# A change to a kernel

A Trainium2 kernel in raw Bass. Each change is traced through the code before it is run; then its result is given, and at the end why.

## The inputs

From the reference program:

~~~python
D_MODEL = 1024
BATCH = 1
SEQ = 256
DEPTH = 2
CHUNK = 64
N_A_LAYERS = DEPTH // 2
N_B_LAYERS = DEPTH - N_A_LAYERS
N_DENSE_FFN = (DEPTH + 1) // 2
N_MOE_FFN = DEPTH // 2
DEEPNORM_ALPHA = (2.0 * DEPTH) ** 0.25
DEEPNORM_BETA = (8.0 * DEPTH) ** -0.25
LN_EPS = 1e-5
RET_HEADS = 4
RET_QK_DIM = D_MODEL // RET_HEADS
RET_V_WIDTH = 2 * D_MODEL
RET_V_DIM = RET_V_WIDTH // RET_HEADS
RET_IN_WIDTH = 2 * D_MODEL + 2 * RET_V_WIDTH
ROPE_BASE = 10000.0
SB_HEADS = 16
SB_HEAD_DIM = D_MODEL // SB_HEADS
SB_QBLOCK = 128
D_FF = 2816
N_EXPERTS = 8
TOP_K = 2
D_EXPERT = 3584
D_MIX = D_MODEL
ATTN_WIDTH = D_MIX // 2
ATTN_HEAD_DIM = 64
ATTN_HEADS = ATTN_WIDTH // ATTN_HEAD_DIM
DILATED_PATTERNS = ((128, 1), (512, 4), (2048, 16))
ROPE_THETA = 10000.0
MLSTM_WIDTH = D_MIX - ATTN_WIDTH
MLSTM_HEADS = 4
MLSTM_HEAD_DIM = MLSTM_WIDTH // MLSTM_HEADS
MLSTM_CHUNK = 128
MLSTM_CONV = 5
PROJ_COLS = 3 * ATTN_WIDTH + 4 * MLSTM_WIDTH + 4 * MLSTM_HEADS
FFN_CONV = 3
def setup_inputs(seed=0):
    out = dict(first_inputs(seed))
    for name, value in second_inputs(seed + 1).items():
        if name != "x":
            out[name + "_2"] = value
    return out
def setup_inputs(seed=0):
    import zlib
    import numpy as np
    out = dict(_drawn_inputs(seed))
    spreads = {}
    factors = {'mlstm_conv_b_2': 2.986, 'mlstm_head_g_2': 2.669, 'ffn_post_g_2': 3.598}
    for name, (base, spread) in spreads.items():
        noise = np.random.default_rng([zlib.crc32(name.encode()), seed]).standard_normal(out[name].shape)
        drawn = base * np.exp(spread * noise) if base else spread * noise
        out[name] = __import__('jax').numpy.asarray(drawn.astype(out[name].dtype))
    for name, factor in factors.items():
        out[name] = (out[name] * factor).astype(out[name].dtype)
    return out
~~~

## The kernel

This version passes the check below. Parts that the changes do not touch are left out, as marked.

~~~python
from contextlib import ExitStack
import numpy as np
import concourse.bass as bass
from concourse import mybir
ACT_STEPS, VEC_STEPS = 5, 107
P = 128
D = 1024
S = 256
TB = S // P
KT = D // P
HALF = 512
F32 = mybir.dt.float32
# ... lines 13 to 20 left out
RET_H, RET_V = 4, 2048
SB_H = 16
# ... lines 23 to 50 left out
DECAY = RET_H * 3 * P
# ... lines 52 to 56 left out
FIRST_CHUNKS = 2 * RET_H + 4 * RET_V // HALF + len(RET_ROWS) + FT + len(FFN_ROWS) + 8 + 4 + len(MIX_ROWS)
FFN_CHUNK = 2 * RET_H + 4 * RET_V // HALF + len(RET_ROWS)
LAYER_FFN_CHUNK = FIRST_CHUNKS + EXPERTS * EXPERT_CHUNKS + 9 + 4 + 4 + len(MIX_ROWS)
MOE_SUMS = 4 + 4 + SB_H // 2 + 4 + EXPERTS // 2 * PAIR_TURN["sum"]
# ... lines 61 to 72 left out
        self.began, self.before, self.per_turn = self.index, self.skew, per_turn
# ... lines 74 to 103 left out
        self.vec_step = sem(tag + "vec_step")
        self.act_step = sem(tag + "act_step")
def program(nc, a, out):
    with ExitStack() as ctx:
# ... lines 108 to 121 left out
        x_tok = sb("x_tok", TB, D)
# ... lines 123 to 137 left out
        mean_var = sb("mean_var", 4, 2)
        std = sb("std", 8)
        rstd = sb("rstd", 8)
# ... lines 141 to 172 left out
        ret_decay = hflat[:, 0:DECAY].rearrange("p (h n) -> p h n", h=RET_H)
        ret_rope = hflat[:, DECAY:DECAY + 2 * S].rearrange("p (i t) -> p i t", i=2)
        ret_p = hflat[:, 2048:2048 + DECAY].rearrange("p (h n) -> p h n", h=RET_H)
# ... lines 176 to 215 left out
        var_ready = sem("var_ready")
# ... lines 217 to 220 left out
        x_ready = sem("x_ready")
# ... lines 222 to 249 left out
        def _(sp):
# ... lines 251 to 273 left out
            for b in range(TB):
                sp.dma_start(x_tok[:, b, :], a["x"][0, b * P:(b + 1) * P, :]).then_inc(x_in, 16)
            for h in range(2 * RET_H):
# ... lines 277 to 335 left out
            for b in range(TB):
                sp.wait_ge(x_ready, 4 * TB + LAYERS * 2 * TB - TB + b + 1)
                sp.dma_start(out[0, b * P:(b + 1) * P, :], x_tok[:, b, :]).then_inc(out_done, 16)
# ... lines 339 to 346 left out
        def _(pool):
# ... lines 348 to 360 left out
            def low_part(flow, count, i, j):
                pool.wait_ge(flow.high_ready, count)
                nc.gpsimd.tensor_tensor(w_low[:, j, SPLIT_AT:], ring[:, i, SPLIT_AT:],
                                        w_high[:, j, SPLIT_AT:].bitcast(F32), ALU.subtract).then_inc(flow.low_pool, 1)
            for k, (g, b_) in enumerate((("ln_mix_g", "ln_mix_b"), ("ln_ffn_g", "ln_ffn_b")) * 2):
# ... lines 366 to 368 left out
                if k >= 2:
                    pool.wait_ge(x_ready, TB * (k - 1))
# ... lines 371 to 382 left out
            pool.wait_ge(x_ready, TB * 4)
# ... lines 384 to 391 left out
        def _(pe):
# ... lines 393 to 485 left out
            def x_transposes():
                n["x"].more(TB)
                pe.wait_ge(x_ready, n["x"].value)
                transposes(lambda b, d: x_tok[:, b, d * P:(d + 1) * P], KT)
                all_taken()
            pe.wait_ge(x_in, 16 * (TB + 1))
            transposes(lambda b, d: x_tok[:, b, d * P:(d + 1) * P], KT)
            all_taken()
            for _ in range(2 * RET_H):
# ... lines 495 to 498 left out
            first = n["tile"].value
            for h in range(RET_H):
                q, k = headT[:, 2 * h:2 * h + 2, :], headT[:, KT + 2 * h:KT + 2 * h + 2, :]
                bank = open_tile()
                for c in range(2):
                    nc.tensor.matmul(bank[:, 0:S], k[:, c, 0:P], q[:, c, :], start=(c == 0), stop=(c == 1))
                for c in range(2):
                    last = nc.tensor.matmul(bank[:, S:S + P], k[:, c, P:S], q[:, c, P:S],
                                            start=(c == 0), stop=(c == 1))
                last.then_inc(flow.tile_ready, 1)
            for h in range(RET_H):
                pe.wait_ge(flow.tile_taken, first + h + 1)
                v = [ret_v[:, b, h * HALF:(h + 1) * HALF] for b in range(TB)]
                bank = open_tile()
                nc.tensor.matmul(bank[:], ret_p[:, h, 0:P], v[0], start=True, stop=True).then_inc(flow.tile_ready, 1)
                bank = open_tile()
                nc.tensor.matmul(bank[:], ret_p[:, h, P:S], v[0], start=True, stop=False)
                nc.tensor.matmul(bank[:], ret_p[:, h, S:S + P], v[1], start=False, stop=True).then_inc(flow.tile_ready, 1)
            n["og"].more(RET_H * TB)
            pe.wait_ge(og_ready, n["og"].value)
            transposes(lambda b, d: g_tok[:, b, d * P:(d + 1) * P], 2 * KT)
            all_taken()
            down(lambda k, b: headT[:, k, b * P:(b + 1) * P], RET_ROWS)
            x_transposes()
            first = n["tile"].value
            for j in range(FT):
                split_feature_tile(j % SPLITS)
            down(lambda k, b: hT[:, k, b * P:(b + 1) * P], FFN_ROWS,
                 lambda k: pe.wait_ge(flow.tile_taken, first + k + 1))
            x_transposes()
            pe.wait_ge(consts_in, CONSTS_IN)
            for _ in range(8):
                feature_tile()
            for _ in range(2):
                token_tiles()
            all_taken()
            opened = {}
            def sb_scores(h):
                po = (h % 2) * 64
                q, k = headT[po:po + 64, KT + h // 2, :], headT[po:po + 64, h // 2, :]
                opened[h] = bank = open_tile()
                nc.tensor.matmul(bank[:, 0:S], k[:, 0:P], q, start=True, stop=False, skip_group_check=True)
                nc.tensor.matmul(bank[:, S:S + P], k[:, P:S], q[:, P:S], start=False, stop=False,
                                 skip_group_check=True).then_inc(z_ready, 1)
            def sb_suffix(h):
                pe.wait_ge(keep_ready, n["keep"].next())
                bank, keep = opened[h], sb_keep[:, h % 4, :]
                nc.tensor.matmul(bank[:, 0:S], suffix[:, 0, :], keep[:, 0:S], start=False, stop=False,
                                 skip_group_check=True)
                nc.tensor.matmul(bank[:, P:S], suffix[:, 1, :], keep[:, S:S + P], start=False, stop=False,
                                 skip_group_check=True)
                nc.tensor.matmul(bank[:, S:S + P], suffix[:, 0, :], keep[:, S:S + P], start=False, stop=True,
                                 skip_group_check=True).then_inc(flow.tile_ready, 1)
            def sb_out(m):
                bank = open_sum()
                for i in range(2):
                    h = 2 * m + i
                    pe.wait_ge(w_ready, n["w"].next())
                    o, w = bank[64 * i:64 * i + 64, 0:S], sb_w[:, h % 4, :]
                    nc.tensor.matmul(o, sb_v[:, 0, h * 64:(h + 1) * 64], w[:, 0:S], start=True, stop=False)
# ... lines 559 to 571 stand in the diff
            bank = open_tile()
            for b in range(TB):
                for k in range(KT):
                    last = nc.tensor.matmul(bank[:, b * EXPERTS:(b + 1) * EXPERTS], xT[:, k, b * P:(b + 1) * P],
                                            router_w[:, k, :], start=(k == 0), stop=(k == KT - 1))
            last.then_inc(flow.tile_ready, 1)
            pe.wait_ge(chosen_ready, 1)
            bank = open_tile()
            nc.tensor.matmul(bank[:, 0:16], earlier[:], rank[:].rearrange("p b e -> p (b e)"), start=True, stop=True)
            nc.tensor.matmul(bank[:, 16:32], suffix[:, 1, :], rank[:].rearrange("p b e -> p (b e)"),
                             start=True, stop=True).then_inc(flow.tile_ready, 1)
            def gather(i):
                pe.wait_ge(flow.choice_ready, n["choice"].next())
                for half in range(2):
                    bank = open_tile()
                    for q in range(4):
                        f = 4 * half + q
                        for b in range(TB):
                            last = nc.tensor.matmul(bank[:, q * CAP:(q + 1) * CAP], x_tok[:, b, f * P:(f + 1) * P],
                                                    choice[:, i, b, :], start=(b == 0), stop=(b == TB - 1))
                    last.then_inc(flow.tile_ready, 1)
                bank = open_tile()
                for b in range(TB):
                    last = nc.tensor.transpose(bank[0:CAP, b * P:(b + 1) * P], choice[:, i, b, :], ident[:])
                last.then_inc(flow.tile_ready, 1)
            def mm3(o, x_parts, w_parts, cols, start, stop):
                (xh, xl), (wh, wl) = x_parts, [w[:, cols] for w in w_parts]
                mm(o, xh, wh, start=start, stop=False)
                nc.tensor.matmul(o, xh, wl, start=False, stop=False)
                return nc.tensor.matmul(o, xl, wh, start=False, stop=stop)
            def expert(i):
                hidden, turned = {}, {}
                chunks = iter(range(EXPERT_CHUNKS))
                all_taken()
                def turn_over(g):
                    pe.wait_ge(flow.tile_taken, hidden[g])
                    bank = open_tile()
                    for q in range(4):
                        last = nc.tensor.transpose(bank[:, q * CAP:(q + 1) * CAP], h_tok[0:CAP, g % 2, q * P:(q + 1) * P],
                                                   ident[0:CAP, 0:CAP])
                    last.then_inc(flow.tile_ready, 1)
                    turned[g] = n["tile"].value
                for g in range(EG):
                    for _ in range(2):
                        bank = open_tile()
                        for part in range(2):
                            w = split_slot(next(chunks) % SPLITS)
                            for kk in range(4):
                                k = 4 * part + kk
                                last = mm3(bank[0:CAP, :], (chosen_high[:, i, k, :], chosen_low[:, i, k, :]), w,
                                           slice(kk * HALF, (kk + 1) * HALF), k == 0, k == KT - 1)
                        last.then_inc(flow.tile_ready, 1)
                    hidden[g] = n["tile"].value
                    if g:
                        turn_over(g - 1)
                acc = open_sums(2)
                k = 0
                for kt in EXPERT_ROWS:
                    if k == 4 * (EG - 2):
                        turn_over(EG - 1)
# ... lines 632 to 789 left out
        def _(act):
# ... lines 791 to 793 left out
            def step(ins):
                ins.then_inc(flow.act_step, 1)
                act.wait_ge(flow.act_step, n["step"].next())
# ... lines 797 to 808 left out
            def layer_norm_roots():
                for b in range(TB):
                    act.wait_ge(var_ready, n["var"].next())
                    nc.scalar.activation(std[:, b:b + 1], mean_var[:, b, 1:2], ACT.Sqrt,
# ... lines 813 to 817 left out
                    act.wait_ge(flow.w_used, n["chunk"].value - SPLITS + 2)
                nc.scalar.activation(w_high[:, j % SPLITS, :], ring[:, i % SLOTS, :], ACT.Copy).then_inc(flow.high_ready, 1)
                pass_chunks(1)
            def pass_chunks(count):
                n["chunk"].more(count), n["land"].more(count)
            def high_tiles():
                for j in range(4):
                    bank = arrived()
                    nc.scalar.activation(x_high[:, 2 * j:2 * j + 2, :].rearrange("p k t -> p (k t)"), bank[:], ACT.Copy)\
                        .then_inc(flow.part_ready, 1)
            def silu_tiles(count):
                for j in range(count):
                    if j + 2 < count:
                        high_part(j + 2, j + 2 >= SPLITS)
                    bank = arrived()
                    act.wait_ge(flow.tile_taken, n["tile"].value - 2)
                    nc.scalar.activation(acted[:, j % 2, 0:S], bank[:, 0:S], ACT.Silu).then_inc(flow.acted_ready, 1)
            act.wait_ge(eps_set, 2)
            copy_tiles(pair(xT), 4)
            for _ in range(2 * RET_H):
                n["tile"].next()
            hand_over()
            copy_tiles(lambda j: ret_v[:, j % 2, (j // 2) * HALF:(j // 2 + 1) * HALF], 8)
            copy_tiles(lambda j: g_tok[:, j % 2, (j // 2) * HALF:(j // 2 + 1) * HALF], 8, ACT.Silu)
            for _ in range(RET_H):
                n["tile"].next()
            for g in range(RET_H * TB // 4):
                for i in range(4):
                    n["tile"].next()
                    act.wait_ge(var_ready, n["var"].next())
                    nc.scalar.activation(std[:, 4 + i:5 + i], mean_var[:, i, 1:2], ACT.Sqrt,
                                         bias=eps[:, 0:1]).then_inc(std_ready, 1)
            hand_over()
            copy_tiles(pair(headT), 8)
            n["sum"].next(), n["sum"].next(), n["sum"].next(), n["sum"].next()
            layer_norm_roots()
            pass_chunks(FFN_CHUNK)
            high_part(0, False), high_part(1, False)
            high_tiles()
            silu_tiles(FT)
            for _ in range(4):
                n["sum"].next()
            layer_norm_roots()
            hand_over()
            copy_tiles(pair(xT), 4)
            copy_tiles(pair(headT), 4)
            copy_tiles(lambda j: headT[:, KT + 2 * j:KT + 2 * j + 2, :].rearrange("p k t -> p (k t)"), 4,
                       scale=64 ** -0.5)
            copy_tiles(lambda j: sb_v[:, j % 2, (j // 2) * HALF:(j // 2 + 1) * HALF], 4)
            act.preload_act_table_set("natural_log_exp_and_others")
            def sb_log(h):
                act.wait_ge(abs_ready, n["abs"].next())
                e = sb_e[:, h % 4, :]
                step(nc.scalar.activation(e, sb_size[:, h % 4, :], ACT.Exp, scale=-1.0))
                nc.scalar.activation(e, e, ACT.Ln, bias=1.0).then_inc(log_ready, 1)
            def sb_exp(h):
                act.wait_ge(flow.tile_taken, n["tile"].next())
                nc.scalar.activation(sb_w[:, h % 4, :], sb_w[:, h % 4, :], ACT.Exp).then_inc(wexp_ready, 1)
            def sb_take(m):
# ... lines 877 to 890 stand in the diff
            hand_over()
            copy_tiles(pair(xT), 4)
            n["tile"].next()
            act.wait_ge(gexp_in, n["gexp"].next())
            nc.scalar.activation(gate[:].rearrange("p b e -> p (b e)"), gate[:].rearrange("p b e -> p (b e)"),
                                 ACT.Exp).then_inc(gexp_ready, 1)
            n["tile"].next()
            hand_over()
            def gathered(i):
                for j in range(2):
                    bank = arrived()
                    nc.scalar.activation(chosen_high[:, i, 4 * j:4 * j + 4, :].rearrange("p k j -> p (k j)"),
                                         bank[:, 0:4 * CAP], ACT.Copy).then_inc(flow.part_ready, 1)
                bank = arrived()
                act.wait_ge(flow.tile_taken, n["tile"].value - 1)
                nc.scalar.activation(choiceT[0:CAP, i, :, :].rearrange("p b t -> p (b t)"), bank[0:CAP, 0:S], ACT.Copy)\
                    .then_inc(flow.tile_taken, 1)
            def turned_over(g):
                bank = arrived()
                nc.scalar.activation(e_high[:, 4 * g:4 * g + 4, :].rearrange("p k j -> p (k j)"), bank[:, 0:4 * CAP],
                                     ACT.Copy).then_inc(flow.part_ready, 1)
            def expert(i):
                chunks = iter(range(EXPERT_CHUNKS))
                def next_high():
                    high_part(next(chunks), flow is main or n["chunk"].index >= SPLITS)
                for _ in range(3):
                    next_high()
                for g in range(EG):
                    next_high(), next_high()
                    bank = arrived()
                    act.wait_ge(flow.tile_taken, n["tile"].value - 1)
                    nc.scalar.activation(acted[0:CAP, g % 2, :], bank[0:CAP, :], ACT.Silu).then_inc(flow.tile_taken, 1)
                    next_high(), next_high()
                    n["tile"].next()
                    if g:
                        turned_over(g - 1)
                for _ in range(EXPERT_CHUNKS - 4 * EG - 4):
                    next_high()
                turned_over(EG - 1)
                next_high()
                if n["sum"].index:
                    act.wait_ge(flow.sum_taken, n["sum"].value)
                for h in range(2):
                    j = n["sum"].index % 4
                    act.wait_ge(flow.sum_ready, n["sum"].next())
                    nc.scalar.activation(rows_e[0:CAP, h * HALF:(h + 1) * HALF], sums[j][0:CAP, :], ACT.Copy)\
                        .then_inc(flow.sum_taken, 1)
                gathered(1 - i)
                n["sum"].more(4)
            pass_chunks(FIRST_CHUNKS - FFN_CHUNK - FT)
            gathered(0)
            with act.Fori(0, EXPERTS // 2) as turn:
                n.enter(turn, land=PAIR_TURN["chunk"], **PAIR_TURN)
                expert(0)
                expert(1)
            n.leave(EXPERTS // 2)
            act.wait_ge(most_ready, 1)
            with act.If(act.value_load(most[0:1, 0:1], min_val=0, max_val=S) > CAP):
                n_main, n, flow = n, Counts("tile", "sum", "chunk", land=Count(SLOTS, 16)), crowd
# ... lines 950 to 960 left out
            with act.Fori(0, LAYERS) as l:
                n.enter(l, land=LAYER_TURN["chunk"], x=4, var=5, lay=1, conv=8, forget=1,
                        rows=1, pin=AT_H, gtap=FT, h=FT, step=ACT_STEPS, **LAYER_TURN)
                def pre_norm_root(b):
                    act.wait_ge(x_ready, n["x"].next())
                    step(nc.scalar.activation(junk[:], x_tok[:, b, :], ACT.Square, accum_out=sq_tot[:, b:b + 1]))
# ... lines 967 to 975 left out
                def post_norm_roots():
                    for b in range(TB):
# ... lines 978 to 983 left out
                        act.wait_ge(var_ready, n["var"].next())
# ... lines 985 to 1034 left out
                act.wait_ge(var_ready, n["var"].next())
# ... lines 1036 to 1053 left out
                    for i in range(2):
                        f = i * FT + j
                        last = nc.scalar.activation(fconv[:, j % 2, i, :], bank[:, i * S:(i + 1) * S], ACT.Identity,
                                                    bias=parL[:, PAR_FTAP_B + f:PAR_FTAP_B + f + 1],
                                                    scale=parL[:, PAR_FTAP + 3 * f + 1:PAR_FTAP + 3 * f + 2])
                    last.then_inc(lin_ready, 1)
                def ffn_act(j):
                    act.wait_ge(gtap_ready, n["gtap"].next())
                    nc.scalar.activation(acted[:, j % 2, 0:S], fconv[:, j % 2, 0, :], ACT.Gelu_apprx_tanh)\
                        .then_inc(flow.acted_ready, 1)
                for s in range(FT + 1):
                    if s + 2 < FT:
                        high_part(s + 2, s + 2 >= SPLITS)
                    if s < FT:
                        if s >= 2:
                            act.wait_ge(h_ready, n["h"].next())
                        ffn_middle(s)
                    if s >= 1:
                        ffn_act(s - 1)
                n["h"].next(), n["h"].next()
                pass_chunks(len(LAYER_ROWS))
                post_norm_roots()
            n.leave(LAYERS)
        @block.vector
        def _(vec):
            n = Counts("tile", "sum", "step", "std", "acted", "log", "wexp", "square", "gexp",
                       "flog", "dexp", "lin", "rot", "chunk", "split", "part")
            flow = main
            tt, stt, ts = nc.vector.tensor_tensor, nc.vector.scalar_tensor_tensor, nc.vector.tensor_scalar
            def step(ins):
                ins.then_inc(flow.vec_step, 1)
                vec.wait_ge(flow.vec_step, n["step"].next())
            def arrived():
                i = n["tile"].index
                vec.wait_ge(flow.tile_ready, n["tile"].next())
                return tiles[i % 4]
            def arrived_sum():
                i = n["sum"].index
                vec.wait_ge(flow.sum_ready, n["sum"].next())
                return sums[i % 4]
            def hand_over():
                vec.wait_ge(flow.tile_taken, n["tile"].value)
            def skip(count):
                for _ in range(count):
                    n["tile"].next()
            def layer_norm(k, experts=False):
                for b in range(TB):
                    for h in range(2):
                        xs = x_tok[:, b, h * HALF:(h + 1) * HALF]
                        if experts:
                            step(stt(xs, xs, ALPHA, y_tok[:, b, h * HALF:(h + 1) * HALF], ALU.mult, ALU.add))
                        else:
                            bank = arrived_sum()
                            stt(xs, xs, ALPHA, bank[:], ALU.mult, ALU.add).then_inc(flow.sum_taken, 1)
                            vec.wait_ge(flow.sum_taken, n["sum"].value)
                        last = nc.vector.bn_stats(stats[:, b, h, :], xs)
                    step(last)
                    nc.vector.bn_aggr(mean_var[:, b, :], stats[:, b, :, :].rearrange("p h s -> p (h s)"))\
                        .then_inc(var_ready, 1)
# ... lines 1113 to 1125 stand in the diff
                vec.wait_ge(flow.high_ready, n["split"].next())
                tt(w_low[:, j, 0:SPLIT_AT], ring[:, i, 0:SPLIT_AT], w_high[:, j, 0:SPLIT_AT].bitcast(F32), ALU.subtract)\
                    .then_inc(flow.low_vec, 1)
            def low_tile(high, low, width):
                bank = arrived()
                vec.wait_ge(flow.part_ready, n["part"].next())
                tt(low.rearrange("p k j -> p (k j)"), bank[:, 0:width],
                   high.bitcast(F32).rearrange("p k j -> p (k j)"), ALU.subtract).then_inc(flow.tile_taken, 1)
            def gated_tiles(count):
                for j in range(count):
                    if j + 2 < count:
                        low_part(j + 2)
                    bank = arrived()
                    vec.wait_ge(flow.acted_ready, n["acted"].next())
                    tt(hT[:, j, :], acted[:, j % 2, 0:S], bank[:, S:2 * S], ALU.mult).then_inc(flow.tile_taken, 1)
            vec.wait_ge(consts_in, CONSTS_IN)
            skip(4)
            hand_over()
            cos = ret_rope[:, 0, :].unsqueeze(1).to_broadcast([P, 2, S])
            sin = ret_rope[:, 1, :].unsqueeze(1).to_broadcast([P, 2, S])
            for h in range(2 * RET_H):
                bank = arrived()[:].rearrange("p (i t) -> p i t", i=2)
                tt(ret_tmp[:, 0:2, :], bank, cos, ALU.mult)
                step(tt(ret_tmp[:, 2:4, :], bank, sin, ALU.mult))
                tt(headT[:, 2 * h, :], ret_tmp[:, 0, :], ret_tmp[:, 3, :], ALU.subtract)
                tt(headT[:, 2 * h + 1, :], ret_tmp[:, 2, :], ret_tmp[:, 1, :], ALU.add).then_inc(flow.tile_taken, 1)
                vec.wait_ge(flow.tile_taken, n["tile"].value)
            skip(16)
            hand_over()
            for h in range(RET_H):
                bank = arrived()
                tt(ret_p[:, h, :], bank[:, 0:3 * P], ret_decay[:, h, :], ALU.mult).then_inc(flow.tile_taken, 1)
            for g in range(RET_H * TB // 4):
                got = []
                for i in range(4):
                    bank = arrived()
                    got.append(bank)
                    step(nc.vector.bn_stats(stats[:, i, 0, :], bank[:]))
                    nc.vector.bn_aggr(mean_var[:, i, :], stats[:, i, 0, :]).then_inc(var_ready, 1)
                for i in range(4):
                    h, b = (4 * g + i) // TB, i % TB
                    o = ret_tmp[:, (i % 2) * 2:(i % 2) * 2 + 2, :].rearrange("p i t -> p (i t)")
                    gs = g_tok[:, b, h * HALF:(h + 1) * HALF]
                    vec.wait_ge(std_ready, n["std"].next())
                    step(nc.vector.reciprocal(rstd[:, i:i + 1], std[:, 4 + i:5 + i]))
                    ts(o, got[i][:], mean_var[:, i, 0:1], rstd[:, i:i + 1], ALU.subtract, ALU.mult)\
                        .then_inc(flow.tile_taken, 1)
                    vec.wait_ge(flow.tile_taken, n["tile"].value - 3 + i)
                    tt(gs, gs, o, ALU.mult).then_inc(og_ready, 1)
            skip(8)
            layer_norm(0)
            n["chunk"].more(FFN_CHUNK)
            low_part(0), low_part(1)
            for j in range(4):
                low_tile(x_high[:, 2 * j:2 * j + 2, :], x_low[:, 2 * j:2 * j + 2, :], HALF)
            gated_tiles(FT)
            layer_norm(1)
            skip(4)
            skip(8 + 4)
            hand_over()
            mask2 = earlier[:].unsqueeze(1).to_broadcast([P, 2, P])
            zs = {}
            def edge(t):
                return t.rearrange("p (i n) -> p i n", i=3)[:, 0:3:2, :]
            def sb_abs(h):
                zs[h] = bank = tiles[(first + h) % 4]
                vec.wait_ge(z_ready, h + 1)
                size = sb_size[:, h % 4, :]
                step(ts(size, bank[:, 0:384], 0.0, None, ALU.min))
                stt(size, bank[:, 0:384], 0.0, size, ALU.max, ALU.subtract).then_inc(abs_ready, 1)
            def sb_soft(h):
                keep = sb_keep[:, h % 4, :]
                vec.wait_ge(log_ready, n["log"].next())
                step(stt(keep, zs[h][:, 0:384], 0.0, sb_e[:, h % 4, :], ALU.max, ALU.add))
                tt(edge(keep), edge(keep), mask2, ALU.mult).then_inc(keep_ready, 1)
            def sb_bound(h):
                bank = arrived()
                ts(sb_w[:, h % 4, :], bank[:, 0:384], 0.0, None, ALU.min).then_inc(flow.tile_taken, 1)
            def sb_mask(h):
                vec.wait_ge(wexp_ready, n["wexp"].next())
# ... lines 1206 to 1220 stand in the diff
            skip(4)
            hand_over()
            bank = arrived()
            nc.vector.tensor_copy(logits[:].rearrange("p b e -> p (b e)"), bank[:, 0:TB * EXPERTS]).then_inc(flow.tile_taken, 1)
            vec.wait_ge(flow.tile_taken, n["tile"].value)
            for e in range(EXPERTS):
                rival = logits[:, :, e:e + 1]
                tt(beaten[:, :, 0:e + 1, e], logits[:, :, 0:e + 1], rival.to_broadcast([P, TB, e + 1]), ALU.is_lt)
                if e < EXPERTS - 1:
                    tt(beaten[:, :, e + 1:, e], logits[:, :, e + 1:],
                       rival.to_broadcast([P, TB, EXPERTS - 1 - e]), ALU.is_le)
            step(nc.vector.tensor_reduce(top[:, :, 0], logits[:], AX.X, ALU.max))
            step(nc.vector.tensor_reduce(rank[:], beaten[:], AX.X, ALU.add))
            ts(rank[:], rank[:], float(2), None, ALU.is_lt).then_inc(chosen_ready, 1)
            tt(gate[:], logits[:], top[:, :, 0:1].to_broadcast([P, TB, EXPERTS]), ALU.subtract).then_inc(gexp_in, 1)
            nc.vector.memset(y_tok[:].rearrange("p b n -> p (b n)"), 0.0)
            vec.wait_ge(gexp_ready, n["gexp"].next())
            step(tt(gate[:], gate[:], rank[:], ALU.mult))
            step(nc.vector.tensor_reduce(top[:, :, 1], gate[:], AX.X, ALU.add))
            step(nc.vector.reciprocal(top[:, :, 1], top[:, :, 1]))
            step(tt(gate[:], gate[:], top[:, :, 1:2].to_broadcast([P, TB, EXPERTS]), ALU.mult))
            nc.vector.memset(route[:, :, :, PASSES * EXPERTS], 0.0)
            for again in range(PASSES):
                of = slice(again * EXPERTS, (again + 1) * EXPERTS)
                nc.vector.tensor_copy(route[:, 0, :, of], rank[:])
                nc.vector.tensor_copy(route[:, 2, :, of], gate[:])
            bank = arrived()
            nc.vector.tensor_copy(logits[:].rearrange("p b e -> p (b e)"), bank[:, 16:32])
            place = route[:, 1, :, 0:EXPERTS]
            step(nc.vector.tensor_copy(place, bank[:, 0:16].rearrange("p (b e) -> p b e", b=TB)))
            tt(place[:, 1, :], place[:, 1, :], logits[:, 0, :], ALU.subtract)
            step(tt(logits[:, 0, :], logits[:, 0, :], logits[:, 1, :], ALU.add))
            for again in range(1, PASSES):
                ts(route[:, 1, :, again * EXPERTS:(again + 1) * EXPERTS], place, float(again * CAP), None, ALU.subtract)
            step(nc.vector.tensor_reduce(top[:, 0:1, 0], logits[:, 0, :], AX.X, ALU.min))
            ts(most[:], top[:, 0:1, 0], -1.0, None, ALU.mult).then_inc(most_ready, 1)
            nc.vector.tensor_copy(logits[:, 0, 0:1], bank[:, 0:1]).then_inc(flow.tile_taken, 1)
            vec.wait_ge(flow.tile_taken, n["tile"].value)
            def choose(v, i):
                step(nc.vector.tensor_copy(route_e[:, i, :], route[:, :, :, bass.ds(v, 1)].rearrange("p r b e -> p (r b e)")))
                for b in range(TB):
                    last = ts(choice[:, i, b, :], places[:], route_e[:, i, TB + b:TB + b + 1],
                              route_e[:, i, b:b + 1], ALU.is_equal, ALU.mult)
                last.then_inc(flow.choice_ready, 1)
            def gathered(i):
                for j in range(2):
                    low_tile(chosen_high[:, i, 4 * j:4 * j + 4, :], chosen_low[:, i, 4 * j:4 * j + 4, :], 4 * CAP)
                skip(1)
            def turned_over(g):
                low_tile(e_high[:, 4 * g:4 * g + 4, :], e_low[:, 4 * g:4 * g + 4, :], 4 * CAP)
            def expert(v, i):
                chunks = iter(range(EXPERT_CHUNKS))
                for _ in range(3):
                    low_part(next(chunks))
                for g in range(EG):
                    for _ in range(4):
                        low_part(next(chunks))
                    n["tile"].next()
                    vec.wait_ge(flow.tile_taken, n["tile"].value)
                    bank = arrived()
                    tt(h_tok[0:CAP, g % 2, :], acted[0:CAP, g % 2, :], bank[0:CAP, :], ALU.mult).then_inc(flow.tile_taken, 1)
# ... lines 1282 to 1291 left out
                for b in range(TB):
                    for h in range(2):
                        bank = arrived_sum()
                        ys = y_tok[:, b, h * HALF:(h + 1) * HALF]
                        stt(ys, bank[:], route_e[:, i, 2 * TB + b:2 * TB + b + 1], ys, ALU.mult, ALU.add)\
# ... lines 1297 to 1313 left out
            with vec.Fori(0, LAYERS) as l:
# ... lines 1315 to 1326 left out
                def pre_norm():
                    for b in range(TB):
                        vec.wait_ge(std_ready, n["std"].next())
                        step(nc.vector.reciprocal(rstd[:, b:b + 1], std[:, b:b + 1]))
                        ts(y_tok[:, b, :], x_tok[:, b, :], rstd[:, b:b + 1], None, ALU.mult).then_inc(tok_ready, 1)
                def post_norm(at):
                    for b in range(TB):
# ... lines 1334 to 1337 left out
                        nc.vector.tensor_reduce(sq_tot[:, b:b + 1], sq_sum[:, b, :], AX.X, ALU.add).then_inc(var_ready, 1)
                        vec.wait_ge(std_ready, n["std"].next())
                        step(nc.vector.reciprocal(rstd[:, b:b + 1], std[:, b:b + 1]))
                        for h in range(2):
                            stt(y_tok[:, b, h * HALF:(h + 1) * HALF], got[h][:], rstd[:, b:b + 1],
                                layer_gain(at + h * HALF, HALF), ALU.mult, ALU.mult).then_inc(flow.sum_taken, 1)
                        vec.wait_ge(flow.sum_taken, n["sum"].value)
                        tt(x_tok[:, b, :], x_tok[:, b, :], y_tok[:, b, :], ALU.add).then_inc(x_ready, 1)
# ... lines 1346 to 1350 left out
                for i in range(2):
                    for b in range(TB):
                        bank = arrived()[:].rearrange("p (h c n) -> p h c n", h=AT_H, c=2)
                        dst = rot[:, i, b, :].rearrange("p (h c n) -> p h c n", h=AT_H, c=2)
                        for t in range(2):
                            tr = rope[:, b, t, :].unsqueeze(1).to_broadcast([P, AT_H, AT_D // 2])
                            for c in range(2):
                                last = tt(rot_tmp[:, t, :, c, :], bank[:, :, c, :], tr, ALU.mult)
                        last.then_inc(flow.tile_taken, 1)
                        vec.wait_ge(flow.tile_taken, n["tile"].value)
                        tt(dst[:, :, 0, :], rot_tmp[:, 0, :, 0, :], rot_tmp[:, 1, :, 1, :], ALU.subtract)
                        last = tt(dst[:, :, 1, :], rot_tmp[:, 0, :, 1, :], rot_tmp[:, 1, :, 0, :], ALU.add)
# ... lines 1363 to 1367 left out
                for j in range(4):
                    vec.wait_ge(flow.tile_taken, n["tile"].next())
                    for t in range(ML_TAPS):
                        for f in (2 * j, 2 * j + 1):
                            w = parL[:, PAR_TAP + f * ML_TAPS + t:PAR_TAP + f * ML_TAPS + t + 1]
                            if t == 0:
                                last = ts(ml_qk[:, f, :], conv[:, f, 0:S], w, None, ALU.mult)
                            else:
                                last = stt(ml_qk[:, f, :], conv[:, f, t:t + S], w, ml_qk[:, f, :], ALU.mult, ALU.add)
# ... lines 1377 to 1383 left out
                for kind, dst in ((0, li), (1, lf)):
                    bank = arrived()
                    for d in range(2):
                        last = ts(dst[:, d, :], bank[0:ML_H, d * S:(d + 1) * S],
                                  gate_biasL[0:ML_H, 2 * d + kind:2 * d + kind + 1], None, ALU.add)
                    last.then_inc(flow.tile_taken, 1)
                vec.wait_ge(flow.tile_taken, n["tile"].value)
                stt(tmp, lf, -1.0, lf, ALU.mult, ALU.min).then_inc(forget_in, 1)
                vec.wait_ge(forget_log, n["flog"].next())
                step(stt(lf, lf, 0.0, tmp, ALU.min, ALU.subtract))
                scan = nc.vector.tensor_tensor_scan
                one = ones_row[0:ML_H, :]
                scan(tmp[:, 0, :], one, lf[:, 0, :], 0.0, ALU.mult, ALU.add)
                step(scan(tmp[:, 1, ::-1], one, lf[:, 1, ::-1], 0.0, ALU.mult, ALU.add))
                step(tt(lw, li, tmp, ALU.subtract))
                scan(mx[:, 0, :], lw[:, 0, :], lw[:, 0, :], 0.0, ALU.max, ALU.max)
                step(scan(mx[:, 1, ::-1], lw[:, 1, ::-1], lw[:, 1, ::-1], 0.0, ALU.max, ALU.max))
                stt(tmp, tmp, -1.0, mx, ALU.mult, ALU.subtract).then_inc(rows_ready, 1)
                skip(4)
                hand_over()
                def at_mask(h):
                    bank = arrived()
                    p = at_p[h % 2]
                    stt(p.rearrange("p b s -> p (b s)"), bank[:], AT_D ** -0.5,
                        reach[:].rearrange("p b s -> p (b s)"), ALU.mult, ALU.add).then_inc(flow.tile_taken, 1)
                    vec.wait_ge(flow.tile_taken, n["tile"].value)
                    step(nc.vector.tensor_reduce(neg_max[:, h % 2, :], p, AX.X, ALU.max))
                    ts(neg_max[:, h % 2, :], neg_max[:, h % 2, :], -1.0, None, ALU.mult).then_inc(p_in, 1)
                def at_weight(h):
                    bank = arrived()
                    tt(at_pT[h % 2].rearrange("p b t -> p (b t)"), bank[:], windows[:].rearrange("p b t -> p (b t)"),
                       ALU.mult).then_inc(flow.tile_taken, 1)
                def at_norm(h):
                    got = arrived_sum()[:, 0:TB * VA].rearrange("p (b d) -> p b d", b=TB)
                    step(nc.vector.reciprocal(den[:, 2 + h % 2, :], got[:, :, AT_D]))
                    for b in range(TB):
                        last = ts(o_tok[:, b, h * AT_D:(h + 1) * AT_D], got[:, b, 0:AT_D], den[:, 2 + h % 2, b:b + 1], None, ALU.mult)
# ... lines 1421 to 1432 left out
                def ml_decay(h):
                    bank = arrived()
                    e = ml_e[h % 2]
                    for d in range(2):
                        for kb in range(TB):
                            last = ts(e[:, d, kb, :], bank[:, d * S:(d + 1) * S], ml_col[:, 0, d, kb, h:h + 1], 0.0,
                                      ALU.add, ALU.min)
# ... lines 1440 to 1442 left out
                    step(tt(flat, flat, ml_mask[:].rearrange("p d s t -> p (d s t)"), ALU.mult))
                    bank = arrived()
                    both = e.rearrange("p d s t -> p d (s t)")
                    tt(both, both, bank[:].unsqueeze(1).to_broadcast([P, 2, HALF]), ALU.mult).then_inc(flow.tile_taken, 1)
                def ml_norm(h):
                    for d in range(2):
                        got = arrived_sum()[:, 0:TB * VM].rearrange("p (b d) -> p b d", b=TB)
                        step(nc.vector.tensor_copy(den[:, d, :], got[:, :, ML_D]))
                        step(stt(den[:, d, :], den[:, d, :], -1.0, den[:, d, :], ALU.mult, ALU.max))
                        step(tt(den[:, d, :], den[:, d, :], ml_col[:, 1, d, :, h], ALU.max))
                        step(nc.vector.reciprocal(den[:, d, :], den[:, d, :]))
                        for b in range(TB):
                            o = o_tok[:, b, AT_W + h * ML_D:AT_W + (h + 1) * ML_D]
                            if d == 0:
                                last = ts(o, got[:, b, 0:ML_D], den[:, d, b:b + 1], None, ALU.mult)
                            else:
                                last = stt(o, got[:, b, 0:ML_D], den[:, d, b:b + 1], o, ALU.mult, ALU.add)
# ... lines 1460 to 1468 left out
                step(tt(sq, hm, hm, ALU.mult))
                nc.vector.tensor_reduce(sq_tot[:].rearrange("p (b h) -> p b h", b=TB),
                                        sq.rearrange("p b (h d) -> p b h d", h=ML_H), AX.X, ALU.add).then_inc(var_ready, 1)
                vec.wait_ge(gains_in, 16 * 3 * LAYERS)
                for b in range(TB):
                    last = tt(ml_o[:, b, :], ml_o[:, b, :], layer_gain(2 * D, ML_W), ALU.mult)
                vec.wait_ge(std_ready, n["std"].next())
                step(nc.vector.reciprocal(rstd[:], std[:]))
                for b in range(TB):
                    last = tt(hm[:, b, :].rearrange("p (h d) -> p h d", h=ML_H),
                              hm[:, b, :].rearrange("p (h d) -> p h d", h=ML_H),
                              rstd[:, b * ML_H:(b + 1) * ML_H].unsqueeze(2).to_broadcast([P, ML_H, ML_D]), ALU.mult)
                step(last)
                tt(hm, hm, ml_o, ALU.mult).then_inc(mixed_ready, 1)
# ... lines 1483 to 1487 left out
                for j in range(4):
                    bank = arrived()
                    vec.wait_ge(flow.part_ready, n["part"].next())
                    for i in range(2):
                        f = 2 * j + i
                        last = stt(x_low[:, f, :], bank[:, i * S:(i + 1) * S], parL[:, PAR_FFN_G + f:PAR_FFN_G + f + 1],
                                   x_high[:, f, :].bitcast(F32), ALU.mult, ALU.subtract)
                    last.then_inc(flow.tile_taken, 1)
                def ffn_taps(j):
# ... lines 1497 to 1499 left out
                    for i in range(2):
                        w = PAR_FTAP + FF_TAPS * (i * FT + j)
                        last = stt(c[:, i, 1:S], bank[:, i * S:i * S + S - 1], parL[:, w:w + 1], c[:, i, 1:S],
                                   ALU.mult, ALU.add)
                    step(last)
                    for i in range(2):
                        w = PAR_FTAP + FF_TAPS * (i * FT + j) + 2
                        last = stt(c[:, i, 0:S - 1], bank[:, i * S + 1:(i + 1) * S], parL[:, w:w + 1], c[:, i, 0:S - 1],
                                   ALU.mult, ALU.add)
                        last.then_inc(gtap_ready if i == 0 else flow.tile_taken, 1)
                    taken[j] = n["tile"].value
                def ffn_mul(j):
                    vec.wait_ge(flow.acted_ready, n["acted"].next())
                    vec.wait_ge(flow.tile_taken, taken[j])
                    tt(hT[:, j, :], acted[:, j % 2, 0:S], fconv[:, j % 2, 1, :], ALU.mult).then_inc(h_ready, 1)
# ... lines 1515 to 1525 left out
def constants():
# ... lines 1527 to 1538 left out
    ang = angles(D // RET_H, 10000.0).T
# ... lines 1540 to 1549 left out
    gamma = 1.0 - 2.0 ** (-5.0 - np.arange(RET_H))
    full = np.where(si.T // CHUNK <= ti.T // CHUNK, gamma[:, None, None] ** np.abs(ti.T - si.T), 0.0)
    full = full * (D // RET_H) ** -0.5
# ... lines 1553 to 1607 left out
~~~

## The check

Each version is built for the chip and then run in the instruction-level simulator with its race detector on. The run must end, and the outputs must be finite and agree with the reference within bounds. A version can fail by a data race, a semaphore race, a deadlock, NaN or inf, wrong values, a read of memory that it has not written, or a refusal by the build. The simulator fills memory that was never written with NaN and refuses most reads of bytes that still belong to an earlier tile.

## Change 1, to the kernel above

~~~diff
--- before.py
+++ after.py
@@ -559,13 +559,13 @@
                     last = nc.tensor.matmul(o[:, P:S], sb_v[:, 1, h * 64:(h + 1) * 64], w[:, S:S + P],
                                             start=False, stop=True)
                 last.then_inc(flow.sum_ready, 1)
-            for s in range(SB_H + 3):
+            for s in range(SB_H + 5):
                 if s < SB_H:
                     sb_scores(s)
-                if 1 <= s <= SB_H:
-                    sb_suffix(s - 1)
-                if s >= 4 and s % 2 == 0:
-                    sb_out((s - 4) // 2)
+                if s >= 6 and s % 2 == 0:
+                    sb_out((s - 6) // 2)
+                if 2 <= s <= SB_H + 1:
+                    sb_suffix(s - 2)
             pe.wait_ge(flow.sum_taken, n["sum"].value)
             down(lambda k, b: xT[:, k, b * P:(b + 1) * P], MIX_ROWS)
             x_transposes()
@@ -877,14 +877,13 @@
                 i = n["sum"].index
                 act.wait_ge(flow.sum_ready, n["sum"].next())
                 nc.scalar.activation(xT[:, m, :], sums[i % 4][:, 0:S], ACT.Copy).then_inc(flow.sum_taken, 1)
-            for s in range(SB_H + 2):
+            for s in range(SB_H + 6):
                 if s < SB_H:
                     sb_log(s)
-                if s >= 2:
-                    sb_exp(s - 2)
-                if s >= 5 and s % 2 == 1:
-                    sb_take((s - 5) // 2)
-            sb_take(SB_H // 2 - 1)
+                if 3 <= s <= SB_H + 2:
+                    sb_exp(s - 3)
+                if s >= 7 and s % 2 == 1:
+                    sb_take((s - 7) // 2)
             for _ in range(4):
                 n["sum"].next()
             layer_norm_roots()
@@ -1113,13 +1112,16 @@
                 vec.wait_ge(gain_in[k % 2], 32 * (k // 2 + 1))
                 g = gain[:, (k % 2) * 2 * D:(k % 2) * 2 * D + D]
                 shift = gain[:, (k % 2) * 2 * D + D:(k % 2) * 2 * D + 2 * D]
+                vec.wait_ge(var_ready, RET_H * TB + TB * (k + 1))
+                for b in range(TB):
+                    xs = x_tok[:, b, :]
+                    last = stt(xs, xs, mean_var[:, b, 0:1], g, ALU.subtract, ALU.mult)
+                step(last)
                 for b in range(TB):
                     xs = x_tok[:, b, :]
                     vec.wait_ge(std_ready, n["std"].next())
                     step(nc.vector.reciprocal(rstd[:, b:b + 1], std[:, b:b + 1]))
-                    step(ts(xs, xs, mean_var[:, b, 0:1], rstd[:, b:b + 1], ALU.subtract, ALU.mult))
-                    step(tt(xs, xs, g, ALU.mult))
-                    tt(xs, xs, shift, ALU.add).then_inc(x_ready, 1)
+                    stt(xs, xs, rstd[:, b:b + 1], shift, ALU.mult, ALU.add).then_inc(x_ready, 1)
             def low_part(j):
                 i, j = n["chunk"].index % SLOTS, j % SPLITS
                 n["chunk"].next()
@@ -1206,15 +1208,15 @@
                 w = sb_w[:, h % 4, :]
                 tt(edge(w), edge(w), mask2, ALU.mult).then_inc(w_ready, 1)
             first = n["tile"].index
-            for s in range(SB_H + 3):
+            for s in range(SB_H + 4):
                 if s < SB_H:
                     sb_abs(s)
                 if 1 <= s <= SB_H:
                     sb_soft(s - 1)
-                if 2 <= s <= SB_H + 1:
-                    sb_bound(s - 2)
-                if s >= 3:
-                    sb_mask(s - 3)
+                if 3 <= s <= SB_H + 2:
+                    sb_bound(s - 3)
+                if s >= 4:
+                    sb_mask(s - 4)
             for _ in range(SB_H // 2):
                 n["sum"].next()
             layer_norm(2)
~~~

### Trace

1. The hunks in order.
 - PE loop: 21 trips instead of 19. `sb_suffix` lags the scores by 2 instead of 1, `sb_out(m)` runs at trip 2m+6 instead of 2m+4, and now stands before the suffix. Touches `tiles`, `sums`, `sb_keep`, `sb_w`, `keep_ready`, `w_ready`.
 - ACT loop: 22 trips. `sb_exp` lags by 3, `sb_take(m)` runs at trip 2m+7, and the tail call after the loop is gone. Touches `sb_w`, `xT`, `sum_taken`.
 - `layer_norm`: adds a wait on `var_ready`, then `(x-mean)*g` for both blocks with one `step`, then `*rstd + shift`. Touches `x_tok`, `gain`, `mean_var`, `rstd`, `vec_step`, `x_ready`.
 - Vector loop: 20 trips. `sb_bound` lags by 3, `sb_mask` by 4.

2. Trip counts. On PE, scores cover 0..15, suffix `2 <= s <= 17` gives heads 0..15, and out at s=6,8,..,20 gives m=0..7. On ACT, exp at s=3..18 gives 0..15, and take at s=7,9,..,21 gives m=0..7, so the removed `sb_take(SB_H // 2 - 1)` is now trip 21. On Vector, bound at 3..18 and mask at 4..19 both give 0..15. Totals of `tile`, `sum`, `keep`, `w` and `wexp` are unchanged, and each is consumed in head order.

3. Does the longer lag overrun the four tile banks? `sb_scores(4)` reuses bank of head 0, so it needs `sb_bound(0)`. That is Vector trip 3, fed by `sb_suffix(0)` at PE trip 2. The body of `open_tile` is left out. Could its threshold be stricter than the fourth previous tile? The retention group on Vector calls `arrived()` for four tiles before its first `tile_taken` increment, so PE must be able to open a fourth tile with three untaken. The threshold is therefore no stricter than index-3, which means head s-4 here. For scores(s), bound(s-4) is at Vector trip s-1, before `sb_abs(s)`. No cycle arises there.

4. Cycle test over the whole ring, middle trip s=10.
 - PE: scores(10) needs bound(6), Vector trip 9. Out(2) needs masks 4 and 5, Vector trips 8 and 9. Suffix(8) needs keep of 8, Vector trip 9.
 - Vector trip 9: abs(9) needs scores(9), PE trip 9; soft(8) needs log(8), ACT trip 8; bound(6) needs suffix(6), PE trip 8; mask(5) needs exp(5), ACT trip 8.
 - ACT trip 8: log(8) needs abs(8); exp(5) needs bound(5), Vector trip 8.
 - Vector trip 8: bound(5) needs suffix(5), PE trip 7.
 Every dependence goes to an earlier trip or to an earlier place in the same trip. At the first out, s=6, masks 0 and 1 are Vector trips 4 and 5. At the last, s=20, mask(15) is Vector trip 19, after exp(15) at ACT trip 18. ACT trip 21 then takes m=7. This closes without deadlock.

5. `sb_w` has four slots, `h % 4`. Bound(h) overwrites the slot that out read for head h-4. For h=4, out(0) is at PE trip 6 and suffix(4) is also at PE trip 6. Is the read finished when bound(4) writes? Within the trip `sb_out` now comes first, and bound(4) waits for `tile_ready` from the last matmul of suffix(4). The Trainium skill's TensorE page states that matmuls start and complete in program order, so that increment follows the reads. For h=5, out(0) is at trip 6 and suffix(5) at trip 7. For h=14, head 10 belongs to m=5 at trip 16, and suffix(14) is trip 16, after it. The swap of the two calls is enough for even heads, and head 14 needs it. The exp in place on ACT waits on `tile_taken` of its head, and mask waits on `wexp_ready`, so the slot has one user at a time.

6. `sb_keep`: soft(h) at Vector trip h+1 overwrites what suffix(h-4) read. Vector waited for that suffix's `tile_ready` in bound(h-4) at trip h-1. For h=4 this is bound(0) at trip 3, soft(4) at trip 5. Closed.

7. `sb_size`: abs(h) overwrites what log(h-4) read; soft(h-2) at trip h-1 waited for a later `log_ready`. `sb_e`: log(h) on ACT overwrites what soft(h-4) read at Vector trip h-3, whose `stt` is stepped, and ACT waits for `abs_ready` of head h, issued after it. Closed.

8. PSUM bank conflicts. PE suffix(h) writes the bank of head h only after `keep_ready` for h, whose predecessor `step(stt(keep, zs[h]...))` finished the last Vector read of scores. Bound(h) reads only after suffix(h). At PE trip 10 the open banks are heads 10, 9, 8 and 7, which are four different banks. A `start=True` clears only its own bank, so the partial sums of heads 8 and 9 keep their bits. The `sums` banks rotate separately: out(4) at PE trip 14 reuses the bank taken at ACT trip 7.

9. After the loop PE waits `sum_taken` to the full value before `down` reads `xT`; take(7) writes `xT[:, 7, :]` with that increment. Closed.

10. The constant in `vec.wait_ge(var_ready, RET_H * TB + TB * (k + 1))`. Retention increments `var_ready` in 2 groups of 4, giving 8 = 4*2. Layer norm k=0 adds 2 and the wait asks 10; k=1 has 12 and asks 12; k=2 has 14 and asks 14; a fourth call with k=3 would have 16 and ask 16. The calls 0, 1 and 2 are printed; the experts' call is left out. `var_ready` of the later LAYERS loop comes afterwards. The increments come from Vector itself, in order, and the wait is at their exact total, so both `bn_aggr` results are in place.

11. `x_tok` hazards. The first `stt` rewrites `x_tok` in place before ACT's roots finish. ACT reads only `mean_var[:, b, 1:2]`, not `x_tok`. The `bn_stats` reads were passed by `step(last)`. The two new `stt` share one step on the second; the PSUM page of the Trainium skill gives Vector as a strict FIFO, so b=0 is finished before b=1's completion. The second pass reads `xs` only after that step. PE reads after `x_ready`, still one increment per block on the final write.

12. `rstd` and `gain`. `rstd[:, b]` is stepped before the `stt` that uses it. The unstepped `stt` for b=0 reads column 0 while the next reciprocal writes column 1, so the bytes differ. Gain is read after `gain_in`; the pool engine refills slot k%2 after `x_ready` reaches TB*(k-1), for k=2 the value 2, which the last shift read sets. The earlier read of `g` was already stepped.

13. Operand legality: `stt` takes two SBUF tensors and a `[P, 1]` scalar, all starting at partition 0, so neither the mismatched-quadrant hang nor the PSUM input limit applies. No buffer grows. Are step totals hard coded? `layer_norm` now steps 3 fewer times per call, but `n["step"].next()` follows it, and `VEC_STEPS` belongs to the LAYERS turn, whose printed body does not call `layer_norm`.

14. Values: `((x-m)*g)*rstd + shift` equals the old expression up to rounding. A nearly tied top-2 choice could flip from rounding, but nothing printed indicates one.

15. Weighing. No fault was found. The riskiest access is the write of `sb_w` in bound(h) for even h against out's read of head h-4; it is closed by `sb_out` standing ahead of `sb_suffix` in the same trip, together with `tile_ready` on the suffix's last matmul. Remaining risk lies in the unseen fourth norm call and in rounding. The forecast is a pass.

Verdict before the run: it passes the check (chance of passing: 91 in 100).

### Result

The version passed the check.

## Why change 1 passed

A near version failed with a data race:

~~~text
RaceCondition: Single-core race (core 0)
READ(mean_var) without proper synchronization with prior op WRITE(mean_var) which is DVE instruction #86, but this READ is only synchronized with DVE instructions through #85.
Prior Instruction I-12975 : DVE BNStatsAggregate wait:S[vec_step]>=26 out=[dt.float32@mean_var_set+2:[[8, 128], [1, 2]]] in=[dt.float32@stats_set+12:[[48, 128], [1, 12]]]  update:S[var_ready]++1
Current Instruction I-12977 : DVE TensorCopy wait:S[gain_in0]>=32 out=[dt.float32@mean_var_set+4:[[8, 128], [2, 2]]] in=[dt.float32@mean_var_set:[[8, 128], [2, 2]]]  update:S[vec_step]++1
Prior Instruction Traceback:
  File 
~~~

From that version to this one:

~~~diff
--- before.py
+++ after.py
@@ -1113,9 +1113,9 @@
                 g = gain[:, (k % 2) * 2 * D:(k % 2) * 2 * D + D]
                 shift = gain[:, (k % 2) * 2 * D + D:(k % 2) * 2 * D + 2 * D]
+                vec.wait_ge(var_ready, RET_H * TB + TB * (k + 1))
                 for b in range(TB):
-                    if b == 0:
-                        step(nc.vector.tensor_copy(mean_var[:, 2:4, 0], mean_var[:, 0:2, 0]))
                     xs = x_tok[:, b, :]
-                    step(stt(xs, xs, mean_var[:, 2 + b, 0:1], g, ALU.subtract, ALU.mult))
+                    last = stt(xs, xs, mean_var[:, b, 0:1], g, ALU.subtract, ALU.mult)
+                step(last)
                 for b in range(TB):
                     xs = x_tok[:, b, :]
~~~

The weak place is the read of `mean_var[:, b, 0:1]` in `layer_norm`. `bn_aggr` signals only `var_ready`, never `vec_step`. In the kernel before the change the first reader stood after `vec.wait_ge(std_ready, ...)`, and ACT issues that root only after its own wait on `var_ready`, so the wait covered the aggregate. The change moves the mean subtraction ahead of `std_ready` and loses that cover.

`vec.wait_ge(var_ready, RET_H * TB + TB * (k + 1))` restores it. The counts are exact: 8 increments from retention, then 2 per norm, so 10, 12 and 14 for the printed calls k = 0, 1, 2.

The near version lacks this line. Its `tensor_copy` of `mean_var[:, 0:2, 0]` waits only on `gain_in0`. The message names that pair: I-12975 writes `mean_var` and updates `var_ready`, and I-12977 reads it while synchronized only through DVE #85, one short of #86. That version also put its copied means in `mean_var[:, 2:4, 0]`; the passing version drops the copy and reads `mean_var` directly.

The deciding rule, that Vector's own order does not cover its read after write, comes from the message. The Trainium skill's VectorE page agrees: DRAIN does not make such a read safe, and a semaphore does.

On a chip. No chip run of this version is shown, and a pass in the simulator leaves that open.

The trace in hindsight. The forecast was right. Step 10 decided it: it counted `var_ready` to 10, 12 and 14 and found the wait at the exact total, with both `bn_aggr` results in place. Step 10 did not name the removed protection, the earlier `std_ready` wait, and step 15 ranked `sb_w` as riskiest, where the near run failed at `mean_var`. Step 3 rested on the left-out body of `open_tile`, inferring its threshold from the retention loop. Steps 10 and 15 left the unseen fourth norm call open, and step 14 left rounding near a tie open; the pass settles both for the simulator and these inputs.

To carry over. When a read is moved ahead of a wait on another engine's result, check whether that wait also covered a same-engine write that signals a different semaphore, and count the replacement wait over every earlier increment of that semaphore.
